# A change to a kernel

A Trainium2 kernel in raw Bass. Each change is traced through the code before it is run; then its result is given, and at the end why.

## The inputs

From the reference program:

~~~python
D_MODEL = 1024
BATCH = 1
SEQ = 256
DEPTH = 2
GRID_W = 64
CTX_LEN = 256
A_HEAD_DIM = 64
A_HEADS = D_MODEL // (2 * A_HEAD_DIM)
A_KV_HEADS = A_HEADS // 4
WINDOW = 128
A_BLOCK = WINDOW
ROPE_BASE = 10000.0
ROPE_AXIS = A_HEAD_DIM // 2
B_DV = 64
B_DK = B_DV // 2
B_HEADS = D_MODEL // (4 * B_DV)
GLA_RANK = 16
GLA_TAU = 16.0
GLA_CHUNK = 16
C_DH = 64
C_HEADS = D_MODEL // (4 * C_DH)
MLSTM_CHUNK = 64
MLSTM_CONV = 3
A_OUT = A_HEADS * A_HEAD_DIM
A_KV = A_KV_HEADS * A_HEAD_DIM
B_KW = B_HEADS * B_DK
B_VW = B_HEADS * B_DV
C_W = C_HEADS * C_DH
MIX_WIDTH = A_OUT + B_VW + C_W
IN_SPLITS = (A_OUT, A_KV, A_KV, B_KW, B_KW, B_VW, B_VW, GLA_RANK, GLA_RANK, C_W, C_W, C_W, 4 * C_HEADS, C_W)
IN_WIDTH = A_OUT + 2 * A_KV + 2 * B_KW + 2 * B_VW + 2 * GLA_RANK + 4 * C_W + 4 * C_HEADS
D_FF = 2816
FFN_RES = 0.5
N_MOD = 9
EPS = 1e-6
kernel_name = 'hybrid_headgroup_diffusion_block'
_drawn_inputs = setup_inputs
def setup_inputs(seed: int = 0) -> dict:
    key = jax.random.key(seed)
    ks = jax.random.split(key, 24)
    def nrm(k, shape, s):
        return jax.random.normal(k, shape, jnp.float32) * s
    n_l = DEPTH
    return {
        'x': nrm(ks[0], (BATCH, SEQ, D_MODEL), 1.0),
        'c': nrm(ks[1], (BATCH, D_MODEL), 1.0),
        'ctx': nrm(ks[2], (BATCH, CTX_LEN, D_MODEL), 1.0),
        'c_ctx': nrm(ks[3], (D_MODEL,), 1.0),
        'ada_w': nrm(ks[4], (n_l, D_MODEL, N_MOD * D_MODEL), D_MODEL ** -0.5),
        'ada_b': nrm(ks[5], (n_l, N_MOD * D_MODEL), 0.02),
        'norm_g': 1.0 + nrm(ks[6], (n_l, 6, D_MODEL), 0.02),
        'ffn1_wg': nrm(ks[7], (n_l, D_MODEL, D_FF), D_MODEL ** -0.5),
        'ffn1_wu': nrm(ks[8], (n_l, D_MODEL, D_FF), D_MODEL ** -0.5),
        'ffn1_wd': nrm(ks[9], (n_l, D_FF, D_MODEL), D_FF ** -0.5),
        'ffn2_wg': nrm(ks[10], (n_l, D_MODEL, D_FF), D_MODEL ** -0.5),
        'ffn2_wu': nrm(ks[11], (n_l, D_MODEL, D_FF), D_MODEL ** -0.5),
        'ffn2_wd': nrm(ks[12], (n_l, D_FF, D_MODEL), D_FF ** -0.5),
        'w_in': nrm(ks[13], (n_l, D_MODEL, IN_WIDTH), D_MODEL ** -0.5),
        'b_in': nrm(ks[14], (n_l, IN_WIDTH), 0.02),
        'w_out': nrm(ks[15], (n_l, MIX_WIDTH, D_MODEL), MIX_WIDTH ** -0.5),
        'attn_sink': nrm(ks[16], (n_l, A_HEADS), 0.5),
        'gla_w_alpha': nrm(ks[17], (n_l, 2, GLA_RANK, B_KW), GLA_RANK ** -0.5),
        'gla_b_alpha': nrm(ks[18], (n_l, 2, B_KW), 0.1),
        'gla_norm': 1.0 + nrm(ks[19], (n_l, B_VW), 0.02),
        'mlstm_conv': nrm(ks[20], (n_l, MLSTM_CONV, 2 * C_W), MLSTM_CONV ** -0.5),
        'mlstm_f_bias': jnp.linspace(3.0, 6.0, C_HEADS, dtype=jnp.float32) + nrm(ks[21], (n_l, 2, C_HEADS), 0.1),
        'mlstm_norm': 1.0 + nrm(ks[22], (n_l, C_W), 0.02),
    }
def setup_inputs(seed=0):
    import zlib
    import numpy as np
    out = dict(_drawn_inputs(seed))
    spreads = {}
    factors = {}
    for name, (base, spread) in spreads.items():
        noise = np.random.default_rng([zlib.crc32(name.encode()), seed]).standard_normal(out[name].shape)
        drawn = base * np.exp(spread * noise) if base else spread * noise
        out[name] = jnp.asarray(drawn.astype(out[name].dtype))
    for name, factor in factors.items():
        out[name] = (out[name] * factor).astype(out[name].dtype)
    return out
~~~

## The kernel

This version passes the check below. Parts that the changes do not touch are left out, as marked.

~~~python
import math
from contextlib import ExitStack
import concourse.bass as bass
from concourse import mybir
ALU = mybir.AluOpType
ACT = mybir.ActivationFunctionType
F32 = mybir.dt.float32
F32R = mybir.dt.float32r
U32 = mybir.dt.uint32
AX_X = mybir.AxisListType.X
P = 128
DM = 1024
KT = DM // P
LAT = 256
# ... lines 15 to 36 left out
A_HEADS, A_DIM, A_GROUPS = 8, 64, 2
B_HEADS, B_DK, B_DV = 4, 32, 64
C_HEADS, C_DIM = 4, 64
RANK, TAU = 16, 16.0
FFN_RES = 0.5
# ... lines 42 to 52 left out
N_PROJ = 21
IN_UNITS = (N_PROJ + 1) // 2
FIRST_LEVEL = 6
Q_TILES = A_HEADS // A_GROUPS
# ... lines 57 to 80 left out
    for layer in range(DEPTH):
# ... lines 82 to 90 left out
def hybrid_block_kernel(nc, x, c, ctx_in, c_ctx, ada_w, ada_b, norm_g, ffn1_wg, ffn1_wu, ffn1_wd, ffn2_wg, ffn2_wu,
# ... lines 92 to 94 left out
    with ExitStack() as stack:
# ... lines 96 to 130 left out
        ident = own("ident", [P, P])
# ... lines 132 to 137 left out
        eps_col = own("eps_col", [P, 1])
# ... lines 139 to 191 left out
        bank = [stack.enter_context(nc.psum_tensor(f"bank{i}", [P, 512], F32)) for i in range(8)]
# ... lines 193 to 216 left out
        MIX = ("proj_ready", "tile_done", "v_turned", "v_ready", "vm_ready", "rot_done", "rope_step", "score", "max_step",
# ... lines 218 to 226 left out
        mixer = {n: sem(n) for n in MIX}
        def wait(eng, semaphore, value):
            if not (isinstance(value, int) and value <= 0):
                eng.wait_ge(semaphore, value)
# ... lines 231 to 235 left out
        def split_hi(act, n, i=0, per=1):
            if n >= len(units):
                return
            s, k, size = n % 2, n // 2 + per * i, units[n][2]
            act.wait_ge(raw_loaded[s], 16 * loads_by(n + 2 * per * i))
            wait(act, unit_used[s], k)
            nc.scalar.activation(w_hi[s][:, 0:size], raw[s][:, 0:size], ACT.Copy).then_inc(hi_ready[s], 1)
        def split_lo(dve, n, i=0, per=1):
            if n >= len(units):
                return
            s, k, size = n % 2, n // 2 + per * i, units[n][2]
            dve.wait_ge(hi_ready[s], k + 1)
            nc.vector.tensor_tensor(w_lo[s][:, 0:size], raw[s][:, 0:size], w_hi[s][:, 0:size].bitcast(F32),
                                    ALU.subtract).then_inc(lo_ready[s], 1)
# ... lines 250 to 280 left out
        first_unit = {}
        for n, (kind, layer, _, _) in enumerate(units):
            first_unit.setdefault((kind, layer), n)
        def second_unit(layer, q):
            return first_unit["in" if q == 1 else f"gu{q // 2}", layer] + 1
        def width(layer, part):
            return LAT if layer == DEPTH - 1 and part > 0 else TOK
# ... lines 288 to 294 stand in the diff
        def pair_done(T, h, grp, d):
            if T == TOK:
# ... lines 297 to 300 left out
        def _(sp):
            sp.dma_start(rows_c[0:KT, :], c.rearrange("a (k p) -> (a k) p", p=P)).then_inc(c_loaded, 16)
            sp.dma_start(rows_c[KT:2 * KT, :], c_ctx.rearrange("(k p) -> k p", p=P)).then_inc(c_loaded, 16)
            sp.dma_start(ident[:], k_ident).then_inc(c_loaded, 16)
# ... lines 305 to 316 left out
            def gate_up(layer, q):
                n0 = first_unit[f"gu{q}", layer]
                src = [w[layer].rearrange("(k p) f -> p k f", p=P) for w in ffn_w[q][0:2]]
                def body(i):
                    for j in range(2):
                        s, k = (n0 + j) % 2, (n0 + j) // 2 + i
                        wait(sp, lo_ready[s], k)
# ... lines 324 to 326 left out
            def down(layer, q):
# ... lines 328 to 330 left out
                def body(i):
                    for j in range(2):
                        s, k = (n0 + j) % 2, (n0 + j) // 2 + i
                        wait(sp, lo_ready[s], k)
# ... lines 335 to 339 left out
            for layer in range(DEPTH):
# ... lines 341 to 360 left out
                sp.wait_ge(mixer["gate_row"], 14)
# ... lines 362 to 364 left out
                def spread(x):
                    h, d = x // 2, x % 2
                    row = (2 * layer + d) * C_HEADS + h
                    wait(sp, mixer["w_ready"], x - 1)
                    sp.dma_start(g_all[d][:, 0:T], g_rows[row:row + 1, 0:T].to_broadcast([P, T])).then_inc(g_loaded[d], 16)
                att_rows = w_out[layer][0:A_HEADS * A_DIM].rearrange("(g j d) f -> g d j f", g=A_GROUPS, j=Q_TILES)
                other_rows = w_out[layer][A_HEADS * A_DIM:DM].rearrange("(k p) f -> p k f", p=P)
                for u in range(KT // 2):
                    if u == 1:
                        sp.wait_ge(g_stored, 32 * (layer + 1))
# ... lines 375 to 381 stand in the diff
                    sp.wait_ge(lo_ready[s], (first_unit["out", layer] + u) // 2)
                    dst = raw[s][:].rearrange("p (k c) -> p k c", k=KT)
                    for g in range(A_GROUPS):
                        sp.dma_start(dst[g * A_DIM:(g + 1) * A_DIM, 0:Q_TILES, :], att_rows[g][:, :, u * 2 * P:(u + 1) * 2 * P])\
                            .then_inc(raw_loaded[s], 16)
                    sp.dma_start(dst[:, Q_TILES:KT, :], other_rows[:, :, u * 2 * P:(u + 1) * 2 * P]).then_inc(raw_loaded[s], 16)
# ... lines 388 to 395 left out
        def _(pool):
            def ada(o, r):
                layer, b = ADA_ORDER[o]
                slot, k = quarter(o, r)
                wait(pool, ada_used[slot], k)
# ... lines 401 to 446 left out
            def gla(layer):
                m, T = mixer, width(layer, 1)
                cum_f, cum_b = gla_cum[:, 0, 0:T], gla_cum[:, 1, 0:T]
                def exponents(lev):
# ... lines 451 to 455 left out
                    wait(pool, m["gla_k"], lev - 1)
# ... lines 457 to 460 left out
                    wait(pool, m["gla_qs"], lev - 1)
# ... lines 462 to 467 left out
                for lev in range(len(LEVELS)):
# ... lines 469 to 471 left out
                    wait(pool, m["gla_mm"], B_HEADS * (lev - 1))
                    nc.gpsimd.tensor_tensor(gla_kq[lev % 2][:, 0, 0:T], proj[:, T_GK, 0:T], gla_x[lev % 2][:, 0, 0:T],
                                            ALU.mult).then_inc(m["gla_k"], 1)
            def convolution(layer, T):
# ... lines 476 to 478 left out
                pool.wait_ge(m["proj_ready"], T_MK + 2)
# ... lines 480 to 495 left out
            def shifts(layer, T):
                m, NQ = mixer, T // P
                for x in range(2 * C_HEADS):
                    d = x % 2
                    pool.wait_ge(g_loaded[d], 16 * (C_HEADS * layer + x // 2 + 1))
                    wait(pool, m["w_ready"], x - 1)
# ... lines 502 to 505 left out
            nc.gpsimd.memset(eps_col[:], EPS).then_inc(eps_ready, 1)
# ... lines 507 to 517 left out
            for name in MIX:
                nc.gpsimd.sem_clear(mixer[name])
# ... lines 520 to 526 left out
        def _(act):
# ... lines 528 to 532 left out
            def ada_row_out(o):
# ... lines 534 to 540 left out
                wait(act, ada_turned, SET_OF[o])
                nc.scalar.activation(ada_row[:], (sum_acc if summed(o) else ada_acc)[:], ACT.Copy).then_inc(ada_rows, 1)
            def norm_in(layer, q, z, T):
                for k in range(KT):
# ... lines 545 to 550 left out
                    wait(act, norm["sq_used"], KT * z + k - 1)
# ... lines 552 to 556 left out
                for k in range(KT):
                    act.wait_ge(norm["scaled"], KT * z + k + 1)
                    for st in range(T // LAT):
                        part = tmp_b[k % 2][:, st * LAT:(st + 1) * LAT]
                        ins = nc.scalar.activation(part, part, ACT.Identity, bias=mod[layer][:, 3 * q, k, st:st + 1],
                                                   scale=mod[layer][:, 3 * q + 1, k, st:st + 1])
# ... lines 563 to 565 left out
            def gate_up(layer, q, g, T):
                n0 = first_unit[f"gu{q}", layer]
                def body(i):
                    if (layer, q) in BESIDE and i >= 2 and i - 2 < SUMMED and last_of_set(BESIDE[layer, q][0] + i - 2):
                        ada_row_out(BESIDE[layer, q][0] + i - 2)
                    for j in range(2):
# ... lines 572 to 575 left out
                        wait(act, gated["prod_ready"], FT * g + f - 1)
# ... lines 577 to 580 left out
            def post_tile(dst, z, t, b, T):
# ... lines 582 to 586 left out
                for st in range(T // LAT):
                    cols = slice(st * LAT, (st + 1) * LAT)
                    ins = nc.scalar.activation(dst[:, t, cols], bank[4 + b][:, cols], ACT.Copy,
                                               scale=mod[z // 3][:, 3 * (z % 3) + 2, t, st:st + 1])
                ins.then_inc(post["y_ready"], 1)
            def down(layer, q, z, T):
                n0 = first_unit[f"dn{q}", layer]
                def body(i):
                    for t in range(2):
                        for j in range(2):
                            ahead = 2 * t + j + 1
                            ahead_of(split_hi, act, n0, i, 4, ahead)
                        if i == 0 and t == 1 and (layer, q) in BESIDE:
                            ada_row_out(BESIDE[layer, q][1] - 1)
                        if i == 1 and t == 0:
                            nc.scalar.activation(eps_root[:], eps_col[:], ACT.Sqrt)
# ... lines 603 to 605 left out
                mean_root(T, post["ss_done"], post["ss_rms"], z + 1)
            def project(layer, m, T):
# ... lines 608 to 614 stand in the diff
                    if t % 2 == 0 and t < N_PROJ - 1:
                        act.wait_ge(m["tile_done"], u + 1)
# ... lines 617 to 620 left out
                    nc.scalar.activation(proj[0:rows, t, 0:Tt], bank[t % 2][0:rows, 0:Tt], ACT.Identity,
                                         bias=vec2[layer][0:rows, t:t + 1]).then_inc(m["proj_ready"], 1)
                    gla_after(t, layer, m, T)
            def gla_after(t, layer, m, T):
                lev = t + 1 - FIRST_LEVEL
                if t == 2:
# ... lines 627 to 632 left out
                    nc.scalar.activation(z, z, ACT.Exp, scale=-1.0).then_inc(m["gla_act"], 1)
                    act.wait_ge(m["gate_act"], 1)
                    nc.scalar.activation(g_b[:], g_b[:], ACT.Exp, scale=-1.0).then_inc(m["gate_act"], 1)
                    act.wait_ge(m["gla_act"], 2)
                    nc.scalar.activation(z, z, ACT.Ln, bias=1.0).then_inc(m["gla_act"], 1)
                    act.wait_ge(m["gate_act"], 2)
                    nc.scalar.activation(g_b[:], g_b[:], ACT.Ln, bias=1.0).then_inc(m["gate_act"], 1)
                elif 0 <= lev < len(LEVELS):
                    act.wait_ge(m["gla_xk"], 2 * lev + 2)
                    act.wait_ge(m["gla_xq"], 2 * lev + 2)
                    nc.scalar.activation(gla_x[lev % 2][:, :, 0:T], gla_x[lev % 2][:, :, 0:T], ACT.Exp,
                                         scale=1.0 / TAU).then_inc(m["gla_ex"], 1)
# ... lines 645 to 655 left out
                elif lev == len(LEVELS):
# ... lines 657 to 659 left out
                    for d in range(2):
                        nc.scalar.activation(gla_x[0][:, d, 0:LAT], gla_cum[:, d, 0:LAT], ACT.Exp, scale=1.0 / TAU)\
                            .then_inc(m["gla_cx"], 1)
                        nc.scalar.activation(gla_x[0][:, d, LAT:TOK], gla_cum[:, d, LAT:TOK], ACT.Exp, scale=-1.0 / TAU,
                                             bias=bt_col[:, d:d + 1]).then_inc(m["gla_cx"], 1)
# ... lines 665 to 669 left out
                elif t == ROPE_AT:
# ... lines 671 to 675 left out
                    act.wait_ge(m["proj_ready"], T_GG + 2)
# ... lines 677 to 681 left out
                elif t == ROPE_AT + 2:
# ... lines 683 to 685 left out
                    nc.scalar.activation(em_col[:].rearrange("p a b -> p (a b)"), bank[GATE_BANK][:, TT * 64:2 * TT * 64], ACT.Exp,
                                         scale=-1.0).then_inc(m["gate_col"], 1)
            def mixing(layer, m, T):
                NQ = T // P
                N = Q_TILES * NQ
                per_head = N // C_HEADS
                lead = 2 if per_head == 4 else 1
                def turned(i):
                    W = TOK if i // Q_TILES < 2 else CTX
                    act.wait_ge(m["turned"], 2 * i + 1)
                    wait(act, m["pv_done"], i - 1)
                    nc.scalar.activation(probs_t[i % 2][:, 0, 0:W], bank[T_BANK][:, 0:W], ACT.Copy).then_inc(m["pt_act"], 1)
# ... lines 698 to 701 left out
                def denominators(qb):
                    act.wait_ge(m["den_turned"], qb + 1)
                    wait(act, m["att_ready"], qb)
                    nc.scalar.activation(den_inv[:], bank[T_BANK][:], ACT.Copy).then_inc(m["den_ready"], 1)
                def decays(x):
# ... lines 707 to 709 left out
                    wait(act, m["num_done"], x - 1)
# ... lines 711 to 713 left out
                    for grp in range(T // LAT):
                        at = 2 * grp
                        for si in range(2):
                            nc.scalar.activation(W[at][:, si, si * P:(si + 1) * P], xg[d][:, 2 * grp + si, :], ACT.Exp,
                                                 bias=a_col[:, 2 * grp + si, r:r + 1])
                        ti = 1 - d
                        nc.scalar.activation(W[at][:, d, ti * P:(ti + 1) * P],
                                             G[:, grp * LAT + ti * P:grp * LAT + (ti + 1) * P], ACT.Exp,
                                             bias=a_col[:, 2 * grp + d, r:r + 1], scale=-1.0)
                    for j in range(2):
                        last = nc.scalar.activation(W[1][:, j, :], G[:, 0:LAT], ACT.Exp,
                                                    bias=a_col[:, 2 + j, r:r + 1], scale=-1.0)
                    last.then_inc(m["w_ready"], 1)
                act.wait_ge(m["gate_col"], 2)
                decays(0)
# ... lines 729 to 736 stand in the diff
                        e = 2 * i + g
                        act.wait_ge(m["max_step"], 3 * i + 3)
                        scores = probs[i % 2][:, g, 0:W] if qb < 2 else bank[S_BANK + g][:, 0:W]
                        nc.scalar.activation(probs[i % 2][:, g, 0:W], scores, ACT.Exp, bias=neg_max[:, e:e + 1],
# ... lines 741 to 746 stand in the diff
                    if step == lead % per_head and h < C_HEADS:
                        decays(2 * h + 1)
                sink_terms(NQ - 1)
# ... lines 750 to 759 stand in the diff
                    else:
                        act.wait_ge(m["yt_full"], f - 3)
                        src = tmp_b[f % 2][:, 0:T]
                    nc.scalar.activation(u_hi[:, f, 0:T], src, ACT.Copy).then_inc(m["yt_hi"], 1)
            def head_norm(m, buffers, ln, root, streams):
                ln_s = buffers[2]
                for g in range(streams):
                    act.wait_ge(m[ln], 6 * g + 5)
                    nc.scalar.activation(ln_s[:, 2, 8 * g:8 * g + 8], ln_s[:, 1, 8 * g:8 * g + 8], ACT.Sqrt,
                                         bias=eps_col[:], scale=1.0 / 64).then_inc(m[root], 1)
            def project_out(layer, z, T):
                n0 = first_unit["out", layer]
                for t in range(KT):
                    if t % 2 == 0:
                        split_hi(act, n0 + t // 2 + 1)
# ... lines 775 to 786 left out
            def vectors():
                act.wait_ge(rows_turned, 2 * DEPTH)
                for la in range(DEPTH):
                    nc.scalar.activation(vec1[la][:, 0, :], bank[4][:, la * P:la * P + MOD_TILES], ACT.Copy).then_inc(vec_ready, 1)
                    for q in range(3):
                        for kind in (1, 2):
                            at = (3 * q + kind) * KT
                            row = la * P + MOD_TILES + (2 * q + kind - 1) * KT
                            nc.scalar.activation(vec1[la][:, 1, at:at + KT], bank[4][:, row:row + KT], ACT.Copy,
                                                 scale=FFN_RES if kind == 2 and q != 1 else 1.0).then_inc(vec_ready, 1)
# ... lines 797 to 815 left out
        def _(dve):
# ... lines 817 to 820 left out
            def norm_in(layer, q, z, T):
# ... lines 822 to 830 left out
                def low(k):
                    dve.wait_ge(norm["uhi_ready"], KT * z + k + 1)
                    nc.vector.tensor_tensor(u_lo[:, k, 0:T], tmp_b[k % 2][:, 0:T], u_hi[:, k, 0:T].bitcast(F32),
                                            ALU.subtract).then_inc(norm["u_ready"], 1)
                for k in range(KT):
                    wait(dve, norm["u_ready"], KT * z + k - 1)
# ... lines 837 to 841 left out
            def ada_sums(o, r):
# ... lines 843 to 847 left out
                if r == 0:
                    wait(dve, ada_added, pair - 1)
                for kk in range(2):
                    for e in range(2):
# ... lines 852 to 855 left out
                        else:
# ... lines 857 to 863 left out
                            ins = nc.vector.scalar_tensor_tensor(acc[:], ada_slot[slot][:, kk, :], c_k, acc[:], ALU.mult, ALU.add)
# ... lines 865 to 868 left out
            def gate_up(layer, q, g, T):
                n0 = first_unit[f"gu{q}", layer]
                def body(i):
                    for j in range(2):
# ... lines 873 to 878 left out
                        wait(dve, gated["ht_ready"], FT * g + f - 1)
# ... lines 880 to 891 left out
            def add_squares(z, t, b, T, first):
# ... lines 893 to 897 left out
                else:
                    dve.wait_ge(post["ysq_added"], (KT - 1) * z + t)
                    ins = nc.vector.tensor_tensor(sq_sum[:, 0:T], sq_sum[:, 0:T], tmp_a[b][:, 0:T], ALU.add)
                ins.then_inc(post["ysq_added"], 1)
            def post_norm(layer, q, z, T, Y):
# ... lines 903 to 905 left out
                def scale(k):
                    wait(dve, post["h_added"], KT * z + k - 1)
# ... lines 908 to 926 left out
            def mod_tables():
                dve.wait_ge(vec_ready, 8 * DEPTH)
                for la in range(DEPTH):
                    for mm in (1, 4, 7):
                        bias = vec1[la][:, 0, mm * KT:(mm + 1) * KT]
                        nc.vector.tensor_scalar(bias, bias, 1.0, None, ALU.add).then_inc(tables, 1)
# ... lines 933 to 935 left out
            def modulation(o):
                dve.wait_ge(ada_turned, SET_OF[o] + 1)
                for e, other in enumerate(ADA_SETS[SET_OF[o]]):
                    layer, b = ADA_ORDER[other]
                    at = b // 2 * KT + b % 2 * 4
                    bias, gain = (vec1[layer][:, w, at:at + 4].unsqueeze(2).to_broadcast([P, 4, 2]) for w in range(2))
                    this = mod[layer][:, b // 2, b % 2 * 4:b % 2 * 4 + 4, :]
                    new = columns(o)[:, 0:32].rearrange("p (k e) -> p k e", e=8)[:, :, 2 * e:2 * e + 2]
                    nc.vector.tensor_tensor(this, new, bias, ALU.add).then_inc(mod_part, 1)
                    dve.wait_ge(mod_part, other + 1)
                    nc.vector.tensor_tensor(this, this, gain, ALU.mult).then_inc(mod_done, 1)
            def mixing(layer, m, T):
                NQ = T // P
                N = Q_TILES * NQ
                per_head = N // C_HEADS
                lead = 2 if per_head == 4 else 1
                dve.wait_ge(m["proj_ready"], N_PROJ)
                nc.vector.tensor_scalar(neg_sink[:], sink[:], -1.0, None, ALU.mult).then_inc(m["sink_step"], 1)
                dve.wait_ge(m["sink_step"], 1)
                def turned(i):
                    W = TOK if i // Q_TILES < 2 else CTX
                    dve.wait_ge(m["turned"], 2 * i + 2)
                    wait(dve, m["pv_done"], i - 1)
# ... lines 959 to 970 left out
                def outputs(qb):
                    dve.wait_ge(m["den_ready"], qb + 1)
                    dve.wait_ge(m["pv_done"], Q_TILES * (qb + 1))
                    nc.vector.tensor_tensor(y_att[:, :, qb * P:(qb + 1) * P], bank[PV_BANK][:].rearrange("p (j q) -> p j q", q=P),
                                            den_inv[:].rearrange("p (j q) -> p j q", q=P), ALU.mult).then_inc(m["att_ready"], 1)
                def centred(h):
                    y, n = hid[:, 0:NQ, h, :], 5 * h
                    nc.vector.tensor_reduce(ml_s[:, 0, h, 0:NQ], y, AX_X, ALU.add).then_inc(m["ml_ln"], 1)
                    dve.wait_ge(m["ml_ln"], n + 1)
                    nc.vector.tensor_scalar(ml_s[:, 3, h, 0:NQ], ml_s[:, 0, h, 0:NQ], -1.0 / 64, None, ALU.mult).then_inc(m["ml_ln"], 1)
                    dve.wait_ge(m["ml_ln"], n + 2)
                    nc.vector.tensor_tensor(y, y, ml_s[:, 3, h, 0:NQ].unsqueeze(2).to_broadcast([P, NQ, C_DIM]), ALU.add).then_inc(m["ml_ln"], 1)
                    dve.wait_ge(m["ml_ln"], n + 3)
                    nc.vector.tensor_tensor(ml_sq[:, 0:NQ, :], y, y, ALU.mult).then_inc(m["ml_ln"], 1)
                    dve.wait_ge(m["ml_ln"], n + 4)
                    nc.vector.tensor_reduce(ml_s[:, 1, h, 0:NQ], ml_sq[:, 0:NQ, :], AX_X, ALU.add).then_inc(m["ml_ln"], 1)
                    dve.wait_ge(m["ml_ln"], n + 5)
                def heads_done(x):
# ... lines 989 to 993 left out
                    def step(ins):
# ... lines 995 to 1029 left out
                for i in range(N):
                    qb, j = i // Q_TILES, i % Q_TILES
                    h, step = (i + lead) // per_head, (i + lead) % per_head
# ... lines 1033 to 1037 left out
                    for g in range(A_GROUPS):
# ... lines 1039 to 1041 left out
                        if qb < 2:
                            wait(dve, m["turned"], e - 3)
# ... lines 1044 to 1054 left out
                    if per_head == 4:
                        if step == 0 and h > 0:
# ... lines 1057 to 1062 left out
                        if step == 2 and h < C_HEADS:
                            weights(h, 0, 0)
                        if step == 3:
                            weights(h, 0, 1)
                            weights(h, 1, 0)
# ... lines 1068 to 1073 stand in the diff
                    if per_head == 2 and step == 0:
                        weights(h - 1, 0, 1)
                        weights(h - 1, 1, 1)
                    if i >= 1 and per_head == 2:
                        turned(i - 1)
                    if j == 0 and qb > 0 and per_head == 2:
                        inverses(qb - 1)
                    if j == Q_TILES - 1:
                        dve.wait_ge(m["max_step"], 3 * i + 3)
                        sink_sums(qb)
                    if per_head == 2 and h > 0:
                        heads_done(2 * h - 2 + step)
                        if step == 1:
                            centred(h - 1)
# ... lines 1088 to 1094 stand in the diff
                        dve.wait_ge(m["yt_ready"], f - 5)
                    nc.vector.scalar_tensor_tensor(tmp_b[f % 2][:, 0:T], bank[TURN_BANKS[f]][:, 0:T], vec2[layer][:, V_GLAN + f - 4:V_GLAN + f - 3],
                                                   proj[:, T_GG + f - 4, 0:T], ALU.mult, ALU.mult).then_inc(m["yt_full"], 1)
                def low(f):
                    dve.wait_ge(m["yt_hi"], OUT_ORDER.index(f) + 1)
                    src = y_att[:, f, 0:T] if f < 4 else tmp_b[f % 2][:, 0:T]
                    nc.vector.tensor_tensor(u_lo[:, f, 0:T], src, u_hi[:, f, 0:T].bitcast(F32), ALU.subtract)\
                        .then_inc(m["yt_ready"], 1)
                dve.wait_ge(m["qk_ready"], 5)
# ... lines 1104 to 1109 stand in the diff
                for tt in range(NQ):
                    ins = nc.vector.tensor_tensor(y_tok[:, tt, 256:512].rearrange("p (h d) -> p h d", d=C_DIM), hid[:, tt, :, :],
# ... lines 1112 to 1119 stand in the diff
                for f in (6, 7):
                    low(f)
# ... lines 1122 to 1135 left out
                    nc.vector.tensor_tensor(proj[:, t:t + n, 0:LAT], proj[:, t:t + n, 0:LAT], rope_tmp[:, 2 * b:2 * b + n, :],
                                            ALU.add).then_inc(m["rope_step"], 1)
# ... lines 1138 to 1144 stand in the diff
                lev = t + 1 - FIRST_LEVEL
                if t == 2:
# ... lines 1147 to 1168 left out
                elif t == 3:
                    dve.wait_ge(m["proj_ready"], T_GQ + 1)
                    nc.vector.tensor_scalar(proj[:, T_GQ, 0:T], proj[:, T_GQ, 0:T], B_DK ** -0.5, None, ALU.mult).then_inc(m["gla_q"], 1)
                    dve.wait_ge(m["gla_q"], 1)
                elif 0 <= lev < len(LEVELS):
                    dve.wait_ge(m["gla_ex"], lev + 1)
                    wait(dve, m["gla_mm"], B_HEADS * (lev - 1))
# ... lines 1176 to 1200 left out
            def keys_convolution(layer, m):
                dve.wait_ge(m["proj_ready"], T_MK + 2)
                dve.wait_ge(m["v_turned"], 2)
                for n, tap in enumerate((1, 0, 2)):
                    wait(dve, m["conv_k"], 2 * n)
# ... lines 1206 to 1245 left out
            def gla_put(lev, m, T):
                if lev == 2:
                    dve.wait_ge(mix_loaded, 16 * MIX_LOADS)
                for h in range(B_HEADS):
                    dve.wait_ge(m["gla_mm"], B_HEADS * lev + h + 1)
                    dve.wait_ge(m["gla_put_act"], B_HEADS + h + 1)
                    wait(dve, m["gla_put"], B_HEADS * (lev - 3) + h + 1)
# ... lines 1253 to 1257 left out
            def head_norm(m, buffers, ln, root, sources, ready, at):
                n = 0
                ln_c, ln_sq, ln_s = buffers
                for g, src in enumerate(sources):
# ... lines 1262 to 1281 left out
                    for t in range(2):
                        four = slice(8 * g + 4 * t, 8 * g + 4 * t + 4)
                        ins = nc.vector.tensor_tensor(y[:, t], ln_c[:, four, :],
                                                ln_s[:, 0, four].unsqueeze(2).to_broadcast([P, 4, 64]), ALU.mult)
                    ins.then_inc(m["y_tok_ready"], 1)
# ... lines 1287 to 1293 left out
            nc.vector.tensor_reduce(pick[:], ident[:].rearrange("p (j r) -> p r j", j=4)[:, 0:8, :], AX_X, ALU.add).then_inc(pick_ready, 1)
# ... lines 1295 to 1313 left out
        def _(pe):
# ... lines 1315 to 1417 left out
            def down(layer, q, g, z, T):
                n0 = first_unit[f"dn{q}", layer]
                half = FT // 2
                def body(i):
                    for t in range(2):
                        wait(pe, post["y_ready"], KT * z + 2 * i + t - 1)
# ... lines 1424 to 1437 left out
            def project(layer, m, z, T):
# ... lines 1439 to 1454 left out
                for t in range(2, N_PROJ):
                    if t % 2 == 0:
                        s = begin(n0 + t // 2)
                    wait(pe, m["proj_ready"], t - 1)
                    for k in range(KT):
                        last = tile(t, k)
                    last.then_inc(m["tile_done"] if t % 2 == 0 and t < N_PROJ - 1 else unit_used[s], 1)
                    gla_after(t, layer, m, z, T)
            def gla_after(t, layer, m, z, T):
                lev = t - FIRST_LEVEL
                if t == 2:
                    pe.wait_ge(mix_loaded, 16 * MIX_LOADS * (layer + 1))
                    pe.wait_ge(m["proj_ready"], T_SMALL + 1)
# ... lines 1468 to 1473 left out
                elif t == 5:
                    pe.wait_ge(m["proj_ready"], T_GV + 2)
# ... lines 1476 to 1482 left out
                elif 0 <= lev <= len(LEVELS):
# ... lines 1484 to 1494 left out
                    for st in range(T // P):
                        tt = st ^ 1 if lev == 0 else st
# ... lines 1497 to 1515 left out
                elif lev == len(LEVELS) + 2:
                    pe.wait_ge(m["gla_cput"], B_HEADS)
                    pe.wait_ge(m["v_ready"], 2)
                    for g in range(T // LAT):
                        for tt in range(2 * g, 2 * g + 2):
                            for h in range(B_HEADS):
                                terms = [(gla_diag[:, h, tt, :], tt), (gla_pair[:, h, tt ^ 1, :], tt ^ 1)]
                                if g == 0:
                                    terms += [(gla_cross[:, h, j, tt * P:(tt + 1) * P], 2 + j) for j in range(2)]
                                at = tt % 2 * 256 + h * B_DV
# ... lines 1526 to 1529 left out
                elif t == ROPE_AT:
# ... lines 1531 to 1535 left out
                    for tt in range(TT):
                        last = nc.tensor.transpose(bank[5][:, tt * P:(tt + 1) * P], proj[:, T_V, tt * P:(tt + 1) * P], ident[:])
                    last.then_inc(m["v_turned"], 1)
                elif t == ROPE_AT + 2:
                    pe.wait_ge(m["v_ready"], 3)
                    pe.wait_ge(m["gate_row"], 15)
                    for which, rows in enumerate((g_i, g_b)):
                        for tt in range(TT):
# ... lines 1544 to 1549 stand in the diff
                for u in range(KT // 2):
                    s = begin(n0 + u)
# ... lines 1552 to 1557 stand in the diff
                            last = products(bank[4 + t % 2][:, 0:T], w_hi[s][:, at], w_lo[s][:, at],
                                            u_hi[:, k, 0:T], u_lo[:, k, 0:T], e == 0, e == KT - 1)
                    last.then_inc(unit_used[s], 1)
                sum_squares(z, T)
            def mixing(layer, m, T):
                NQ = T // P
                N = Q_TILES * NQ
                per_head = N // C_HEADS
                lead = 2 if per_head == 4 else 1
                n_groups = len(groups(T))
                def scores(i):
                    qb, j = i // Q_TILES, i % Q_TILES
                    keys = slice(0, TOK) if qb < 2 else slice(LAT, TOK)
                    W = keys.stop - keys.start
                    if i > 0 and (i - 1) // Q_TILES < 2:
                        pe.wait_ge(m["max_step"], 3 * i - 1)
                    else:
                        wait(pe, m["exp_done"], 2 * i)
# ... lines 1576 to 1578 left out
                                         start=True, stop=True).then_inc(m["score"], 1)
                def turn(i):
                    n = 4 if i // Q_TILES < 2 else 2
# ... lines 1582 to 1589 stand in the diff
                def values(i):
                    qb, j = i // Q_TILES, i % Q_TILES
                    first_tile = 0 if qb < 2 else 2
                    n = TT - first_tile
                    pe.wait_ge(m["pt_act"], i + 1)
                    pe.wait_ge(m["pt_dve"], i + 1)
                    if j == 0:
                        wait(pe, m["att_ready"], qb)
                    for cc in range(n):
                        for g in range(A_GROUPS):
                            r = slice(g * A_DIM, (g + 1) * A_DIM)
                            last = nc.tensor.matmul(bank[PV_BANK][r, j * P:(j + 1) * P], v_tok[:, first_tile + cc, r],
                                                    probs_t[i % 2][:, g, cc * P:(cc + 1) * P], start=(cc == 0), stop=(cc == n - 1))
# ... lines 1603 to 1609 stand in the diff
                            last = nc.tensor.matmul(bank[T_BANK][g * A_DIM:(g + 1) * A_DIM, j * P:(j + 1) * P],
                                                    row_sum[:, at:at + 1].to_broadcast([P, A_DIM]), ident[:], start=True, stop=True)
                    last.then_inc(m["den_turned"], 1)
                def keys_queries(h, grp):
                    at, st0 = groups(T)[grp]
                    r = slice(h % 2 * C_DIM, h % 2 * C_DIM + C_DIM)
                    t0 = LAT if at == 2 else 0
                    n = n_groups * h + grp
                    if n >= 2:
                        pe.wait_ge(m["p_ready"], pair_done(T, (n - 2) // n_groups, (n - 2) % n_groups, 1))
                    for si in range(2):
                        st = st0 + si
                        last = nc.tensor.matmul(bank[KQ_BANK + n % 2][:, si * LAT:(si + 1) * LAT], qk_conv[r, 2 + h // 2, st * P:(st + 1) * P],
                                                qk_conv[r, h // 2, t0:t0 + LAT], start=True, stop=True)
                    last.then_inc(m["kq_done"], 1)
                def numerators(x):
# ... lines 1626 to 1628 left out
                    wait(pe, m["hid_step"], 5 * x - 1)
                    for tt in range(NQ):
                        grp, ti = tt // 2, tt % 2
# ... lines 1632 to 1635 left out
                        at = tt * (C_DIM + 1)
                        for e, (wt, st) in enumerate(terms):
# ... lines 1638 to 1648 stand in the diff
                        for tt in range(2 * g, 2 * g + 2):
                            for v in range(2):
# ... lines 1651 to 1665 stand in the diff
                        keys_queries(0, 0)
                        if per_head == 2:
                            keys_queries(0, 1)
                    if i == 1:
                        pe.wait_ge(m["vm_ready"], 2)
                    if per_head == 2 and 0 < h <= C_HEADS:
                        numerators(2 * h - 2 + step)
                    if 1 <= i <= N:
                        turn(i - 1)
                    if i >= 2:
# ... lines 1676 to 1694 stand in the diff
            pe.wait_ge(x_loaded, 32)
            pe.wait_ge(c_ready, 1)
            for k in range(KT):
                wait(pe, x_copied, k - 3)
                for tt in range(TT):
                    last = nc.tensor.transpose(bank[k % 4][:, tt * P:(tt + 1) * P], rows_x[:, tt, k * P:(k + 1) * P], ident[:])
# ... lines 1701 to 1704 left out
            for la in range(DEPTH):
                for v in range(2):
                    at = (2 * v + la) * P
                    nc.tensor.transpose(bank[4][:, at:at + P], rows_v[2 * la + v][:], ident[:]).then_inc(rows_turned, 1)
# ... lines 1709 to 1712 left out
            for layer in range(DEPTH):
                m, z = mixer, 3 * layer
# ... lines 1715 to 1737 left out
def _constants():
    import numpy as np
    ident = np.eye(P, dtype=np.float32)
# ... lines 1741 to 1785 left out
~~~

## The check

Each version is built for the chip and then run in the instruction-level simulator with its race detector on. The run must end, and the outputs must be finite and agree with the reference within bounds. A version can fail by a data race, a semaphore race, a deadlock, NaN or inf, wrong values, a read of memory that it has not written, or a refusal by the build. The simulator fills memory that was never written with NaN and refuses most reads of bytes that still belong to an earlier tile.

## Change 1, to the kernel above

~~~diff
--- before.py
+++ after.py
@@ -288,7 +288,7 @@
         SPREAD_BANK = 5
         S_BANK, T_BANK, PV_BANK, KQ_BANK, NUM_BANK = 0, 2, 4, 5, 7
         GATE_BANK, MV_BANKS = 5, (7, 4)
-        TURN_BANKS = {4: 5, 5: 6, 6: 7, 7: 5}
+        TURN_BANKS = {4: 5, 5: 6, 6: 7, 7: 0}
         OUT_ORDER = (4, 5, 0, 1, 2, 3, 6, 7)
         def groups(T):
             return [(0, 0), (1, 2)] + ([(2, 2)] if T == TOK else [])
@@ -375,7 +375,7 @@
                         sp.wait_ge(mixer["rope_step"], 9)
                         spread(0)
                         spread(1)
-                    if u == KT // 2 - 1:
+                    if u == 2:
                         for hd in range(2, 2 * C_HEADS):
                             spread(hd)
                     s = (first_unit["out", layer] + u) % 2
@@ -608,7 +608,7 @@
                 n0 = first_unit["in", layer]
                 for t in range(N_PROJ):
                     u = t // 2
-                    if t % 2 == 0 and t > 0:
+                    if t % 2 == 0 and 0 < t < N_PROJ - 1:
                         split_hi(act, n0 + u + 1)
                     Tt = T if t in LAT_ONLY else TOK
                     rows = P if t != T_SMALL else GATE_ROW + 4 * C_HEADS
@@ -729,8 +729,6 @@
                 for i in range(N):
                     qb, j = i // Q_TILES, i % Q_TILES
                     W = TOK if qb < 2 else CTX
-                    if j == 1 and qb > 0:
-                        denominators(qb - 1)
                     if j == 0 and qb > 0:
                         sink_terms(qb - 1)
                     for g in range(A_GROUPS):
@@ -741,6 +739,10 @@
                                              scale=A_DIM ** -0.5, accum_out=row_sum[:, e:e + 1]).then_inc(m["exp_done"], 1)
                     if i >= 1:
                         turned(i - 1)
+                    if i == 2:
+                        split_hi(act, first_unit["out", layer])
+                    if j == 1 and qb > 0:
+                        denominators(qb - 1)
                     h, step = (i + lead) // per_head, (i + lead) % per_head
                     if step == lead - 1 and h < C_HEADS:
                         decays(2 * h)
@@ -750,10 +752,11 @@
                 turned(N - 1)
                 nc.scalar.activation(proj[:, T_OG:T_OG + 2, 0:T], proj[:, T_OG:T_OG + 2, 0:T], ACT.Sigmoid).then_inc(m["qk_ready"], 1)
                 denominators(NQ - 1)
-                act.wait_ge(m["ml_ln"], 5 * C_HEADS)
-                nc.scalar.activation(ml_s[:, 2, :, 0:NQ], ml_s[:, 1, :, 0:NQ], ACT.Sqrt, bias=eps_col[:], scale=1.0 / 64)\
-                    .then_inc(m["ml_sqrt"], 1)
                 for f in OUT_ORDER:
+                    if f == 6:
+                        act.wait_ge(m["ml_ln"], 5 * C_HEADS)
+                        nc.scalar.activation(ml_s[:, 2, :, 0:NQ], ml_s[:, 1, :, 0:NQ], ACT.Sqrt, bias=eps_col[:], scale=1.0 / 64)\
+                            .then_inc(m["ml_sqrt"], 1)
                     if f < Q_TILES:
                         act.wait_ge(m["att_ready"], NQ)
                         src = y_att[:, f, 0:T]
@@ -1068,6 +1071,8 @@
                             weights(h, 1, 1)
                         if step == 2 and h > 0:
                             centred(h - 1)
+                    if i == 2:
+                        split_lo(dve, first_unit["out", layer])
                     if per_head == 2 and step == 1 and h < C_HEADS:
                         weights(h, 0, 0)
                         weights(h, 1, 0)
@@ -1088,7 +1093,6 @@
                 turned(N - 1)
                 inverses(NQ - 1)
                 heads_done(2 * C_HEADS - 1)
-                centred(C_HEADS - 1)
                 def gated_out(f):
                     dve.wait_ge(m["yt_turned"], f - 3)
                     if f >= 6:
@@ -1104,6 +1108,11 @@
                 gated_out(4)
                 gated_out(5)
                 outputs(NQ - 1)
+                for f in (4, 5, 0, 1):
+                    low(f)
+                centred(C_HEADS - 1)
+                for f in (2, 3):
+                    low(f)
                 dve.wait_ge(m["ml_sqrt"], 1)
                 nc.vector.reciprocal(ml_s[:, 0, :, 0:NQ], ml_s[:, 2, :, 0:NQ]).then_inc(m["ml_ln"], 1)
                 dve.wait_ge(m["ml_ln"], 5 * C_HEADS + 1)
@@ -1112,8 +1121,6 @@
                                                   ml_s[:, 0, :, tt].unsqueeze(2).to_broadcast([P, C_HEADS, C_DIM]), ALU.mult)
                     if tt % 2 == 1:
                         ins.then_inc(m["y_tok_ready"], 1)
-                for f in (4, 5, 0, 1, 2, 3):
-                    low(f)
                 dve.wait_ge(m["qk_ready"], 6)
                 for f in (6, 7):
                     gated_out(f)
@@ -1138,7 +1145,7 @@
             def project(layer, m, T):
                 n0 = first_unit["in", layer]
                 for t in range(N_PROJ):
-                    if t % 2 == 0 and t > 0:
+                    if t % 2 == 0 and 0 < t < N_PROJ - 1:
                         split_lo(dve, n0 + t // 2 + 1)
                     gla_after(t, layer, m, T)
             def gla_after(t, layer, m, T):
@@ -1544,6 +1551,12 @@
                             at = (which * TT + tt) * 64
                             last = nc.tensor.transpose(bank[GATE_BANK][:, at:at + 64], rows[:, tt * P:(tt + 1) * P], ident[0:64, 0:64])
                         last.then_inc(m["gate_turned"], 1)
+            def turn_out(f, T):
+                m = mixer
+                for tt in range(T // P):
+                    last = nc.tensor.transpose(bank[TURN_BANKS[f]][:, tt * P:(tt + 1) * P],
+                                               y_tok[:, tt, (f - Q_TILES) * P:(f - Q_TILES + 1) * P], ident[:])
+                last.then_inc(m["yt_turned"], 1)
             def project_out(layer, m, z, T):
                 n0 = first_unit["out", layer]
                 pe.wait_ge(m["att_ready"], T // P)
@@ -1552,6 +1565,10 @@
                     for t in range(2 * u, 2 * u + 2):
                         wait(pe, post["y_ready"], KT * z + t - 1)
                         for e, k in enumerate(OUT_ORDER):
+                            if t == 0 and k == 6:
+                                pe.wait_ge(m["y_tok_ready"], 2 * (T // LAT))
+                                turn_out(6, T)
+                                turn_out(7, T)
                             if t == 0:
                                 pe.wait_ge(m["yt_ready"], e + 1)
                             at = slice(2 * k * P + t % 2 * P, 2 * k * P + t % 2 * P + P)
@@ -1582,8 +1599,8 @@
                     for g in range(A_GROUPS):
                         pe.wait_ge(m["exp_done"], 2 * i + g + 1)
                         wait(pe, m["pt_dve"] if g else m["pt_act"], i)
-                        if g == 0:
-                            wait(pe, m["den_ready"], (i - 4) // Q_TILES + 1 if i % Q_TILES == 0 else 0)
+                        if g == 0 and i % Q_TILES == 1:
+                            wait(pe, m["den_ready"], i // Q_TILES)
                         for cc in range(n):
                             last = nc.tensor.transpose(bank[T_BANK + g][:, cc * P:(cc + 1) * P], probs[i % 2][:, g, cc * P:(cc + 1) * P], ident[:])
                         last.then_inc(m["turned"], 1)
@@ -1603,7 +1620,7 @@
                     last.then_inc(m["pv_done"], 1)
                 def denominators(qb):
                     pe.wait_ge(m["den_step"], 2 * qb + 2)
-                    pe.wait_ge(m["pt_act"], Q_TILES * (qb + 1))
+                    pe.wait_ge(m["pt_act"], min(Q_TILES * (qb + 1) + 1, N))
                     for j in range(Q_TILES):
                         for g in range(A_GROUPS):
                             at = qb * A_HEADS + j * A_GROUPS + g
@@ -1638,11 +1655,6 @@
                             last = nc.tensor.matmul(bank[NUM_BANK][:, at:at + C_DIM + 1], wt, vm_tok[:, st, h, :],
                                                     start=(e == 0), stop=(e == len(terms) - 1))
                     last.then_inc(m["num_done"], 1)
-                def turn_out(f):
-                    for tt in range(NQ):
-                        last = nc.tensor.transpose(bank[TURN_BANKS[f]][:, tt * P:(tt + 1) * P],
-                                                   y_tok[:, tt, (f - Q_TILES) * P:(f - Q_TILES + 1) * P], ident[:])
-                    last.then_inc(m["yt_turned"], 1)
                 def turn_values():
                     pe.wait_ge(m["y_tok_ready"], T // LAT)
                     for g in range(2):
@@ -1651,15 +1663,16 @@
                                 at = (tt % 2 * 2 + v) * P
                                 last = nc.tensor.transpose(bank[MV_BANKS[g]][:, at:at + P], proj[:, T_MV + v, tt * P:(tt + 1) * P], ident[:])
                         last.then_inc(m["v_turned"], 1)
-                pe.wait_ge(m["proj_ready"], N_PROJ)
+                pe.wait_ge(m["proj_ready"], N_PROJ - 2)
                 pe.wait_ge(m["rope_step"], 9)
                 for i in range(N + 2):
                     h, step = (i + lead) // per_head, (i + lead) % per_head
-                    if i % Q_TILES == 1 and i >= Q_TILES:
-                        denominators(i // Q_TILES - 1)
                     if i < N:
                         scores(i)
+                    if per_head == 4 and i == 2:
+                        keys_queries(0, 2)
                     if i == 0:
+                        pe.wait_ge(m["proj_ready"], N_PROJ)
                         turn_values()
                         pe.wait_ge(m["qk_ready"], 4)
                         pe.wait_ge(m["gate_col"], 2)
@@ -1676,19 +1689,17 @@
                         values(i - 2)
                     if i == N:
                         pe.wait_ge(m["p_ready"], pair_done(T, C_HEADS - 1, n_groups - 1, 1))
-                        turn_out(4)
-                        turn_out(5)
-                    if per_head == 4 and step > 0 and h < C_HEADS:
+                        turn_out(4, T)
+                        turn_out(5, T)
+                    if per_head == 4 and step > 0 and h < C_HEADS and i != 1:
                         keys_queries(h, step - 1)
                     if per_head == 4 and step < 2 and 0 < h <= C_HEADS:
                         numerators(2 * h - 2 + step)
                     if per_head == 2 and step == 0 and h < C_HEADS:
                         keys_queries(h, 0)
                         keys_queries(h, 1)
-                pe.wait_ge(m["y_tok_ready"], 2 * (T // LAT))
-                turn_out(6)
-                pe.wait_ge(m["yt_full"], 1)
-                turn_out(7)
+                    if i % Q_TILES == 1 and i >= Q_TILES:
+                        denominators(i // Q_TILES - 1)
             pe.wait_ge(c_loaded, 48)
             pe.wait_ge(c_silu, 1)
             nc.tensor.transpose(bank[0][:, 0:2 * KT], rows_c[:], ident[0:2 * KT, 0:2 * KT]).then_inc(c_turned, 1)
~~~

### Trace

1. The diff in order.
- `TURN_BANKS[7]` goes from bank 5 to bank 0.
- SP issues `spread(2..7)` at `u == 2` instead of `u == 3`, before the `raw` load of out unit 2 (`g_all`, `g_loaded`, `raw_loaded`, `lo_ready`).
- ACT `project` no longer splits unit n0+11 at t=20.
- ACT `mixing`: `denominators(qb-1)` moves behind `turned(i-1)`, `split_hi` of out unit 0 goes to i=2, and the Sqrt on `ml_s` goes before f=6.
- DVE: `split_lo` of out unit 0 goes to i=2. `low(4,5,0,1)`, `centred(3)` and `low(2,3)` now come before the reciprocal. The t=20 `split_lo` is removed.
- PE: `turn_out` moves to the outer scope, and f=6,7 run inside `project_out` at t=0, k=6. The `yt_full >= 1` wait is dropped.
- PE `turn`: the `den_ready` wait moves to i%4==1. `denominators` waits `pt_act` at min(4(qb+1)+1, N) and sits at the loop end.
- PE `mixing`: the entry wait drops from `N_PROJ` to `N_PROJ - 2`, and the full wait comes after `scores(0)`. `keys_queries(0, 2)` moves from i=1 to i=2.

2. `turn_out(7)` and bank 0. Could scores in bank 0 still be read? PE has passed `turn(N-1)`, which waited `exp_done` 2N. In layer 0 the late exps read the bank directly and are counted there; for qb<2 the exp follows `max_step`, whose DVE steps take the scores into `probs`. The bank is free. Its next reader is `gated_out(7)`, which waits `yt_turned >= 4`. The dropped `yt_full` wait guarded bank 5, which f=7 no longer uses.

3. Bank 7 for f=6 was `NUM_BANK`. The wait `y_tok_ready >= 2*(T//LAT)` is met by DVE instructions that depend on `hid`, after `heads_done(7)`. Banks 4 and 5 in `project_out`: t=0 uses bank 4, with `att_ready >= T//P` waited. t=1 uses bank 5, the bank of f=4, and by then PE has waited `yt_ready >= 8`, which lies beyond `gated_out(4)`. The transposes inside the bank 4 group target banks 7 and 0. The Trainium skill (PSUM page) says the written bits are cleared per bank, so the open partial sum keeps its bits.

4. Tail cycle? ACT runs f=4 (`yt_full` 1), f=5 (2), 0..3 (`att_ready`), Sqrt (`ml_ln` 20), 6, 7. DVE runs `gated_out(4)`, `gated_out(5)`, `outputs`, four `low` calls needing `yt_hi` 1..4, `centred(3)` bringing `ml_ln` to 20, `low(2)`, `low(3)` with `yt_hi` 5 and 6, then `ml_sqrt`. PE turns 6 and 7 after `yt_ready` 6, and `gated_out(6)` waits `yt_turned` 3. `tmp_b[0]` is rewritten after `yt_ready` 1 and `tmp_b[1]` after 2. The chain advances. Aliases of `u_hi` and `u_lo` are not printed.

5. Out unit 0. n = n0+11, the slot of n0+9. At i=2 ACT waits `raw_loaded` and `unit_used[s] >= n//2`, and the n0+9 products finished at t=19. DVE waits `hi_ready[s] >= k+1`. SP issued the u=0 load earlier, behind `gate_row` 14 and the `lo_ready` of n0+9. Load u=1 needs n0+10, split at t=18. Load u=2 comes behind `spread(7)`, which needs `w_ready` 6, while ACT wants unit 2 only in `project_out`. Can `split_lo` at i=2 block ACT's `turned(1)`? For layer 1 PE i=2 is `scores(2)`, `numerators(1)`, `turn(1)`; it needs `hid_step` 4 and `pt_dve` 1, both from DVE i=1. No cycle there.

6. `keys_queries(0, 2)`, n=2, bank 5: it waits `pair_done(T,0,0,1)`. DVE at i=1 (step 3) issues `weights(0,0,1)`, `(0,1,0)`, `(0,1,1)`, which of the `keys_queries` calls need only `keys_queries(0,0)` and `(0,1)`, both from PE i=0. `numerators(0)` follows at the end of PE i=2. The count n keeps its order.

7. Denominators. PE i=5 does `turn(4)`, `values(3)`, then `denominators(0)` waiting `pt_act` 5. ACT i=5 does `turned(4)` first, then `denominators(0)`. `turn(5)` waits `den_ready >= 1`. Last: i=17, `pt_act` 16, and ACT has `turned(15)` before it. In layer 0, PE i=5 (h=1, step 3) now runs `keys_queries(1,2)` before `denominators(0)`, waiting for DVE's `weights(1,0,1)` at i=5. If DVE called `outputs(0)` ahead of those weights there would be a cycle; the call's place is left out, so this is undecided.

8. The entry of PE `mixing`. Tile t of `project` lands in `bank[t % 2]`, as ACT's `bank[t % 2][0:rows, 0:Tt]` shows. So t=19 is in bank 1 and t=20 in bank 0. PE before t=20 waits `proj_ready >= 19`, meaning tiles 0..18 were read out. Then it passes `gla_after(20)` and enters `mixing`, where `wait_ge(m["proj_ready"], N_PROJ - 2)` is again 19. That adds nothing. `scores(0)` has i=0: `wait(pe, m["exp_done"], 0)` is skipped by `value <= 0`. It writes `S_BANK + g`, banks 0 and 1, as the exp operand `bank[S_BANK + g]` confirms. The wait for 21 comes only after it.

9. Does another wait order ACT's reads of tiles 19 and 20? `tile_done` and `unit_used` order ACT after PE, not the reverse. `rope_step >= 9` comes from DVE adding `rope_tmp` to rotated tiles. `T_V` is transposed at `ROPE_AT` and a further step exists at `ROPE_AT + 2 <= 20`, which suggests the roped tiles are earlier ones. The exact DVE waits are left out. The new `N_PROJ` wait behind `scores(0)` would be needless if `rope_step` already implied 21.

10. Consequence: after the t=20 matmuls, ACT still has to run the Identity activation out of bank 0, while PE may start `scores(0)` for g=0 in bank 0, and g=1 in bank 1 against the t=19 read. The Trainium skill's PSUM page calls a TensorE write beside a ScalarE read in one bank and quadrant a collision, and the overwrite also races the data. The old `wait_ge(m["proj_ready"], N_PROJ)` closed both.

11. Weighing. The bank 0/1 overlap is the first fault met, and no printed wait closes it. The hidden `rope_step` chain could close it, and the hidden place of `outputs(0)` could hide a deadlock. The forecast is a data race in PSUM between `scores(0)` and the read-out of the last two projection tiles.

Verdict before the run: it fails with a data race (chance of passing: 27 in 100).

### Result

The version failed with a data race.

~~~text
PsumBankConflict: PSUM bank conflict (core 0): PE WRITE(bank1) and the earlier Activation READ(bank1) both use PSUM bank 1, partitions 0-31, and nothing orders them: the earlier instruction is Activation instruction #275 and engine PE is only synchronized with Activation instructions through #272.
Prior Instruction I-2009 : ACT Activation wait:S[unit_used1]>=24 out=[dt.float32@proj_101_set+9728:[[10752, 128], [1, 512]]] in=[dt.float32@bank1_set:[[512, 128], [1, 512]], dt.float32@vec2_0_72_set+19:[[39, 128], [1, 1]], 1, 0] func=ActivationFunctionType.Identity  update:S[proj_ready]++1
Current Instruction I-10053 :  PE Matmult out=[dt.float32@bank1_set:[[512, 128], [1, 512]]] in=[dt.float32@proj_101_set+690688:[[10752, 64], [1, 512]], dt.float32@proj_101_set+691712:[[10752, 64], [1, 128]]] start_tensor_calc=True stop_tensor_calc=True tile_size=(64, 128) tile_position=(64, 0)  update:S[score]++1
~~~

## Trying a fix

Steps 8 and 10 found it. Activation #275 is tile 19's read (`vec2` offset 19) of bank1; PE's `score` write, tile_position (64, 0), is ordered only through #272, because the entry wait is `N_PROJ - 2`. Bank 0, tile 20, needs the full `N_PROJ` there too.

~~~diff
--- before.py
+++ after.py
@@ -1664,5 +1664,5 @@
                                 last = nc.tensor.transpose(bank[MV_BANKS[g]][:, at:at + P], proj[:, T_MV + v, tt * P:(tt + 1) * P], ident[:])
                         last.then_inc(m["v_turned"], 1)
-                pe.wait_ge(m["proj_ready"], N_PROJ - 2)
+                pe.wait_ge(m["proj_ready"], N_PROJ)
                 pe.wait_ge(m["rope_step"], 9)
                 for i in range(N + 2):
~~~

A count of 21 puts ACT's reads of tiles 19 and 20 before both halves of `scores(0)`; ACT reaches it without needing `mixing` on PE, so no cycle arises, and the later equal wait is harmless. The rest of the change is still unrun: the hidden place of `outputs(0)` against `keys_queries(1, 2)`, and hidden aliases of `u_hi` and `u_lo` under the earlier `low` calls, could each show a second fault. Chance of passing: 70 in 100.

The patched version passed the check.

The pass bears out the cause: 21 ahead of `scores(0)` orders both read-outs before banks 0 and 1 are written. It is a cure, though the patched version was not run on a chip. It gives up only the early start of `scores(0)`; a count of 20 would not serve, as g=0 writes tile 20's bank. The second `N_PROJ` wait at i=0 is now redundant and could be deleted.

## Why change 1 failed

The rule comes from the message and the PSUM page: a bank's read-out must be ordered before TensorE writes that bank again. Before the change, the entry wait for `N_PROJ` did this for both banks. By that page a chip would be harmed if the accesses overlap: a collision error and mostly wrong data for the reader. The matmul could also overwrite a tile before it is read.

The trace in hindsight. The forecast before the first run was right. Steps 8 and 10 decided it, and they hold. Step 9 rested on left-out DVE waits and an unprinted `ROPE_AT`. The failing run settles that doubt: `rope_step >= 9` does not cover the tile 19 read. Step 7 left open whether the place of `outputs(0)` makes a cycle. The patched version has the same moved denominators and ran to the end, so no deadlock lies there. It also keeps the moves that steps 2 to 6 find ordered, and step 4's unprinted aliases of `u_hi` and `u_lo` gave no failure there.

To carry over. When a wait at a phase boundary is lowered by n, list the PSUM banks that the last n producers' results sit in and compare them with the banks that the next phase writes before the full wait is made.
